# A change to a kernel

A Trainium2 kernel in raw Bass. Each change is traced through the code before it is run; then its result is given, and at the end why.

## The inputs

From the reference program:

~~~python
D_MODEL = 1024
BATCH = 1
SEQ = 512
DEPTH = 2
N_MIXERS = 3
HEAD_DIM = 64
DIFF_HEADS = D_MODEL // (2 * HEAD_DIM)
ATTN_QBLOCK = 128
DIL_HEADS = D_MODEL // HEAD_DIM
DIL_PATTERNS = ((128, 1), (512, 4), (2048, 16))
DIL_QBLOCK = 64
RWKV_HEADS = D_MODEL // HEAD_DIM
DECAY_LORA = 64
AAA_LORA = 64
GATE_LORA = 128
MEM_LEN = 256
XATT_HEADS = 4
D_FF = 2816
CONV_WIDTH = 3
ALPHA = (2 * DEPTH) ** 0.25
BETA = (8 * DEPTH) ** -0.25
LN_EPS = 1e-5
GN_EPS = 64e-5
NEG_INF = -1e30
N_A = len(range(0, DEPTH, N_MIXERS))
N_B = len(range(1, DEPTH, N_MIXERS))
N_C = len(range(2, DEPTH, N_MIXERS))
DEPTH_2 = 1
CHUNK = 64
GLA_HEADS = 4
GLA_DK = 64
GLA_DV = 128
GLA_GATE_RANK = 16
GLA_TAU = 16.0
ATT_HEADS = 8
ATT_DH = 64
IDX_HEADS = 8
IDX_DH = 32
TOPK_MAX = 256
Q_BLOCK = CHUNK
REL_BUCKETS = 32
REL_MAX_DIST = 128
N_GROUPS = 4
EXPERTS_PER_GROUP = 8
N_EXPERTS = N_GROUPS * EXPERTS_PER_GROUP
EXPERT_TOPK = 2
D_EXPERT = 128
EPS = 1e-6
GLA_QK_W = GLA_HEADS * GLA_DK
def setup_inputs(seed=0):
    out = dict(first_inputs(seed))
    for name, value in second_inputs(seed + 1).items():
        if name != "x":
            out[name + "_2"] = value
    return out
def setup_inputs(seed=0):
    import zlib
    import numpy as np
    out = dict(_drawn_inputs(seed))
    spreads = {}
    factors = {'diff_lambda': 5.7,
     'diff_subln': 3.174,
     'ffn_conv_b': 3.189,
     'g_gla_2': 10.674,
     'g_q_2': 8.0,
     'g_k_2': 8.0,
     'b_rg_2': 26.809,
     'b_re_2': 17.576,
     'rel_bias_2': 4.168,
     'g_ffn_2': 2.86}
    for name, (base, spread) in spreads.items():
        noise = np.random.default_rng([zlib.crc32(name.encode()), seed]).standard_normal(out[name].shape)
        drawn = base * np.exp(spread * noise) if base else spread * noise
        out[name] = jnp.asarray(drawn.astype(out[name].dtype))
    for name, factor in factors.items():
        out[name] = (out[name] * factor).astype(out[name].dtype)
    return out
~~~

## The kernel

This version passes the check below. Parts that the changes do not touch are left out, as marked.

~~~python
import math
from contextlib import ExitStack
import numpy as np
import concourse.bass as bass
from concourse import mybir
F32 = mybir.dt.float32
F32R = mybir.dt.float32r
I32 = mybir.dt.int32
ALU = mybir.AluOpType
ACT = mybir.ActivationFunctionType
AX_X = mybir.AxisListType.X
P = 128
T = 512
TT = T // P
D = 1024
KC = D // P
# ... lines 17 to 19 left out
UC = 256
# ... lines 21 to 28 left out
EXPERTS, GROUPS, PER_GROUP = 32, 4, 8
TILES = 7
# ... lines 31 to 55 left out
    def at(self):
        return slice(self.base, self.base + 1) if self.reg is None or self.step == 0 else bass.ds(self.v, 1)
def tables():
    f = np.float32
    eye = np.eye(P, dtype=f)
    half = np.zeros((P, P), f)
# ... lines 62 to 65 left out
    idx = np.tile(np.arange(PER_GROUP, dtype=f), 16)
    const = np.concatenate([eye, half, np.full((P, P), 1 / D, f), np.full((P, P), 1 / P, f), later, rep,
# ... lines 68 to 89 left out
    spare_rows = np.zeros((P, TILES, PER_GROUP + 1), f)
    spare_rows[:, :, PER_GROUP] = T + t[:, None] + P * np.arange(TILES)[None, :]
    return {"one_row": np.ones((1, T), f), "zeros": np.zeros((P, D), f), "spare_rows": spare_rows, "const": const, "route": route, "diff_bias": diff_bias.astype(f), "dil_bias": dil_bias,
            "inv_slope": inv_slope, "onehot": onehot}
def program(nc, a, out):
    with ExitStack() as ctx:
        base = (nc.sbuf_base + 31) // 32 * 32
        def at(name, kb, shape, dt=F32):
            return nc.alloc_sbuf_tensor_at(name, shape, dt, offset=base + int(kb * 1024))
        def sem(name):
            return ctx.enter_context(nc.semaphore(name))
# ... lines 101 to 103 left out
        raw = at("raw", 48, [P, 2, KC, UC])
        wh = at("wh", 64, [P, 2, KC, UC], F32R)
# ... lines 106 to 119 left out
        A0 = 146
# ... lines 121 to 145 left out
        x_v = at("x_v", A0 + 32, [P, 2, D])
# ... lines 147 to 169 left out
        e_tok = at("e_tok", A0 + 16, [P, TT, D])
# ... lines 171 to 174 left out
        m_tmp = at("m_tmp", A0 + 49, [P, TT, GROUPS, PER_GROUP])
        m_e = at("m_e", A0 + 49.5, [P, 5, TT, PER_GROUP])
        m_g = at("m_g", A0 + 50.25, [P, 16, TT])
        m_oh = at("m_oh", A0 + 50.5, [P, 3, TT, GROUPS])
        p_w = at("p_w", A0 + 50.75, [P, 192])
        p_row = at("p_row", A0 + 51.5, [P, TT], I32)
        p_group = at("p_group", A0 + 51.75, [P, 3], I32)
        e_cw = at("e_cw", A0 + 52, [P, TILES, PER_GROUP + 1])
        m_cw = at("m_cw", A0 + 52.5, [P, TT, PER_GROUP + 1])
        p_token = at("p_token", A0 + 52.75, [P, TILES], I32)
        e_sg = at("e_sg", A0 + 53, [P, 2, 2, P])
        e_hid = at("e_hid", A0 + 55, [P, 2, 2, P])
        e_rows = at("e_rows", A0, [P, 2, D])
        e_xh = at("e_xh", 16, [P, 2, KC, P], F32R)
        e_xl = at("e_xl", 24, [P, 2, KC, P], F32R)
        e_hh = at("e_hh", 32, [P, 2, PER_GROUP, P], F32R)
# ... lines 191 to 198 stand in the diff
        s_e3 = at("s_e3", A0 + 4, [P, 2, T])
        s_pt = at("s_pt", A0, [P, 2, T])
        s_z02 = at("s_z02", A0 + 54, [P, 2, T])
        gate_a = at("gate_a", A0 + 38, [P, KC, T])
        gate_b = at("gate_b", A0 + 14, [P, KC, T])
        gh = at("gh", 114, [P, TT, T], F32R)
        gl = at("gl", 122, [P, TT, T], F32R)
        sh = at("sh", 130, [P, TT, T], F32R)
        sl = at("sl", 138, [P, TT, T], F32R)
        s_z13 = (at("s_z13a", 136, [P, T]), at("s_z13b", 144, [P, T]))
        g_st = at("g_st", 130, [P, 2, 8, P])
        i_r = at("i_r", 142, [P, 2, T])
        ps = ctx.enter_context(nc.psum_tensor("ps", [P, 8, T], F32))
        flat = ps[:, :, :].rearrange("p b n -> p (b n)")
        sorted_x = nc.dram_tensor("sorted_x", [TILES * P, D], F32).ap()
        sorted_cw = nc.dram_tensor("sorted_cw", [TILES * P, PER_GROUP + 1], F32).ap()
        sorted_r = nc.dram_tensor("sorted_r", [TILES * P, D], F32).ap()
# ... lines 216 to 238 left out
        UNITS = 191
        raw_in = [sem("raw_in0"), sem("raw_in1")]
        hi_done, lo_done = sem("hi_done"), sem("lo_done")
        chunk_done = sem("chunk_done")
        drained = [sem("drained0"), sem("drained1")]
        rows_landed = [sem(f"rows_landed{n}") for n in range(4)]
        tables_in, p_in, m_in, lam_in, zs_out = (sem(n) for n in ("tables_in", "p_in", "m_in", "lam_in", "zs_out"))
        zc_out, mean_mm, keep_mm = sem("zc_out"), sem("mean_mm"), sem("keep_mm")
        z_line = sem("z_line")
        lam_step = sem("lam_step")
        xh_ready, xl_ready = sem("xh_ready"), sem("xl_ready")
        scaled, sq_done, acc_s_done, acc_q_done = sem("scaled"), sem("sq_done"), sem("acc_s_done"), sem("acc_q_done")
        stat_mm, ln_act, ln_dve = sem("stat_mm"), sem("ln_act"), sem("ln_dve")
        cent, nrm, z_ready = sem("cent"), sem("nrm"), sem("z_ready")
        d_qk, d_scored, d_negm, d_exp, d_rec, d_mix = (sem("d_" + n) for n in ("qk", "scored", "negm", "exp", "rec", "mix"))
        d_half, d_tr, d_ptr, d_pv, d_osb, d_st, d_ln, d_on, d_z = (
            sem("d_" + n) for n in ("half", "tr", "ptr", "pv", "osb", "st", "ln", "on", "z"))
        ah_ready, al_ready = sem("ah_ready"), sem("al_ready")
        lbias_in = sem("lbias_in")
        l_qk, l_scored, l_negm, l_exp, l_rec, l_mix, l_tr, l_ptr, l_pv, l_ah, l_al = (
            sem("l_" + n) for n in ("qk", "scored", "negm", "exp", "rec", "mix", "tr", "ptr", "pv", "ah", "al"))
        mh_done, ml_done = sem("mh_done"), sem("ml_done")
        x_qk, x_max, x_negm, x_exp, x_rec, x_mix, x_tr, x_ptr, x_pv, x_ah, x_al = (
            sem("x_" + n) for n in ("qk", "max", "negm", "exp", "rec", "mix", "tr", "ptr", "pv", "ah", "al"))
        sm_done, wi_tr, wi_s, i_qk, i_relu, i_acc, i_cut, i_mask, i_edge = (
            sem(n) for n in ("sm_done", "wi_tr", "wi_s", "i_qk", "i_relu", "i_acc", "i_cut",
                             "i_mask", "i_edge"))
        wa_in, g_mm, g_abs, g_la, g_ex, g_kd, g_state, g_o, g_sq, g_st_mm, g_ln, g_n, g_y, \
            g_hh, g_ll = (sem(n) for n in ("wa_in", "g_mm", "g_abs", "g_la", "g_ex", "g_kd",
                                           "g_state", "g_o", "g_sq", "g_st_mm", "g_ln", "g_n", "g_y", "g_hh",
                                           "g_ll"))
        q_sq, q_mm, q_ln, q_n = (sem("q_" + n) for n in ("sq", "mm", "ln", "n"))
        lines_in = [sem("lines_in0"), sem("lines_in1")]
        gated = sem("gated")
        s_bm, s_qk, s_scored, s_negm, s_exp, s_rec, s_mix, s_tr, s_ptr, s_pv, s_hh, s_ll = (
            sem("s_" + n) for n in ("bm", "qk", "scored", "negm", "exp", "rec", "mix", "tr", "ptr", "pv", "hh", "ll"))
# ... lines 275 to 281 stand in the diff
        r_in = [sem("r_in0"), sem("r_in1")]
        o_out = [sem("o_out0"), sem("o_out1")]
        f_cd, f_left, f_gd, f_hh, f_hl = (sem("f_" + n) for n in ("c", "left", "g", "hh", "hl"))
        NORM_AT = [(n + 1, 3 * n + 3) for n in range(6)] + [(6, 20), (8, 22)]
        MEAN, SQUARE, VAR, RSTD = 4, 5, 6, 7
        MIXED = 7
        def dil_units(pg, j):
            first = 6 + 9 * (pg // 2) + 4 * (pg % 2) + j
            if pg < DIL_H // 2 - 1 and j < 3:
                return [(Lin(U_ATT[1] + first), pg + 1, j, None)]
            if pg >= DIL_H // 2 - 2:
                return []
            group = pg // 2 + 1
            if pg % 2 == 0:
                return [(Lin(U_ATT[1] + first), None, 0, group)]
            return [(Lin(U_ATT[1] + first + k), None, k + 1, group) for k in range(2)]
# ... lines 298 to 309 left out
        def s_e(n, hd):
            return s_e012[:, n % 4, hd] if n % 4 < 3 else s_e3[:, hd]
        def s_z(p, hd):
            return s_z13[hd][:] if p % 2 else s_z02[:, hd]
        def i_m(i, a, b):
            row = P * (i * (i + 1) // 2)
            return i_mask_of[:, row + a:row + b]
        HIDDEN, DOWN = 0, 1
        PAIRS = PER_GROUP // 2
        EXPERT_PAIRS = TILES * PAIRS
        EXPERT_UNITS = []
        for g in range(EXPERT_PAIRS + 2):
            if g < EXPERT_PAIRS:
                EXPERT_UNITS += [(HIDDEN, g, half) for half in range(2)]
# ... lines 324 to 329 stand in the diff
                return [(tile + 1, q - 1)]
            return []
        def hidden_bank(g):
            return ps[:, (0, 1, 7)[g % 3]]
        def gates_and_ups(g):
            return hidden_bank(g).rearrange("p (e s n) -> p s e n", e=2, s=2)
        def turned_after(v):
            turned = []
            for back in (1, 2):
                if v >= back:
                    kind, g, half = EXPERT_UNITS[v - back]
                    if kind == HIDDEN and half == 1 and (back == 1) == (g == EXPERT_PAIRS - 1):
                        turned.append(g)
            return turned
# ... lines 344 to 350 left out
        def emptied(eng, u):
            eng.wait_ge(drained[slot_of(u)], (u.half() * 2 + 2).v)
        def over(eng, u0, n, body, peel=2):
# ... lines 354 to 357 left out
            if pairs > 1:
                with eng.Fori(0, pairs) as i:
# ... lines 360 to 368 left out
        def _(sp):
            def load(u, *parts):
# ... lines 371 to 373 left out
                for dst, src in parts:
                    sp.dma_start(dst(s), src).then_inc(raw_in[s], 16)
            def square(u, w, col, k0=0, kcs=KC):
# ... lines 377 to 379 left out
                load(u, (lambda s: raw[:, s, 0:h, :], w3[:, k0:k0 + h, cols]),
                     (lambda s: raw[:, s, h:kcs, :], w3[:, k0 + h:k0 + kcs, cols]))
            def pair(u, w, c0, c1):
                w3 = w.rearrange("(k p) n -> p k n", p=P)
                load(u, (lambda s: raw[:, s, :, 0:P], w3[:, :, bass.ds(c0, P)]),
                     (lambda s: raw[:, s, :, P:UC], w3[:, :, bass.ds(c1, P)]))
# ... lines 386 to 389 left out
            square(Lin(1), qkv, D)
# ... lines 391 to 396 left out
            def diff_unit(u):
                square(Lin(u), qkv, u // 3 * UC + u % 3 * D)
# ... lines 399 to 401 left out
            def after_attention(layer, w_o):
# ... lines 403 to 405 left out
                sp.dma_start(memory_in[:], a["mem"]).then_inc(m_in, 16)
# ... lines 407 to 425 left out
            def dil_load(u, pg, p, group):
                if group is None:
                    pair(u, lqkv, 3 * p * D + pg * P, (3 * p + 1) * D + pg * P)
                else:
                    square(u, lqkv, (3 * p + 2) * D + group * UC)
            sp.wait_ge(x_ptr, TT)
            sp.dma_start(l_bias[:], a["dil_bias"]).then_inc(lbias_in, 16)
            sp.dma_start(inv_slope, a["inv_slope"]).then_inc(lbias_in, 16)
# ... lines 434 to 442 left out
            load(Lin(U_SM), (lambda s: raw[:, s, :, 0:40], w3[:, :, C_KI:C_KI + 40]),
                 (lambda s: raw[:, s, :, 64:80], w3[:, :, C_AL:C_AL + 16]))
# ... lines 445 to 459 left out
            for n, (u, col) in enumerate(((U_QB, C_QB), (U_KB, C_KB), (U_VB, C_VB))):
# ... lines 461 to 476 left out
            line_bias(2)
            square(Lin(U_GB), w_in, C_GB)
            line_bias(3)
            for k in range(1, 4):
                square(Lin(U_GB + k), w_in, C_GB + k * UC)
            br_g = a["w_br_gla_2"][0].rearrange("(k p) n -> p k n", p=P)
            br_s = a["w_br_att_2"][0].rearrange("(k p) n -> p k n", p=P)
            over(sp, U_BR, KC, lambda u, k: load(
                u, (lambda s: raw[:, s, 0:4, 0:P], br_g[:, :, bass.ds((k * P).v, P)]),
                (lambda s: raw[:, s, 4:8, 0:P], br_s[:, :, bass.ds((k * P).v, P)])))
            over(sp, U_OUT, 4, lambda u, k: square(u, a["w_out_2"][0], (k * UC).v))
            w_gate = a["w_gate_2"][0].rearrange("e (p k) n -> p e k n", k=KC)
            w_up = a["w_up_2"][0].rearrange("e (p k) n -> p e k n", k=KC)
# ... lines 490 to 503 stand in the diff
                if tile >= 2:
                    sp.wait_ge(e_xtr, 2 * (tile - 1))
                sp.dma_start(e_rows[:, tile % 2, :], sorted_x[tile * P:(tile + 1) * P, :]
                             ).then_inc(lines_in[tile % 2], 16)
            def residual_rows(tile):
                if tile >= 2:
                    sp.wait_ge(y_sb, tile - 1)
                sp.dma_start(e_res[:, tile % 2, :], sorted_r[tile * P:(tile + 1) * P, :]).then_inc(r_in[tile % 2], 16)
            sp.wait_ge(chunk_done, 2 * U_OUT)
            sp.wait_ge(b_sum, KC)
            expert_weights(0, 0)
            expert_weights(1, 0)
            sp.dma_start(m_rb[:, 0:EXPERTS], a["b_re_2"].to_broadcast([P, EXPERTS])).then_inc(route_in, 16)
            sp.dma_start(m_rb[:, EXPERTS:36], a["b_rg_2"].to_broadcast([P, GROUPS])).then_inc(route_in, 16)
            load(Lin(U_RT),
                 (lambda s: raw[:, s, :, 0:EXPERTS], a["w_re_2"][0].rearrange("(k p) n -> p k n", p=P)),
                 (lambda s: raw[:, s, :, EXPERTS:36], a["w_rg_2"][0].rearrange("(k p) n -> p k n", p=P)))
            sp.wait_ge(lo_done, U_RT)
            expert_weights(2, 0)
            sp.wait_ge(z_ready, KC * 8)
# ... lines 524 to 532 stand in the diff
            over_group = [sp.value_load(p_group[0:1, n:n + 1], min_val=0, max_val=GROUPS - 1)
# ... lines 534 to 543 stand in the diff
                    expert_weights(v, tile if tile < GROUPS else over_group[tile - GROUPS])
        @block.gpsimd
# ... lines 546 to 554 stand in the diff
                assert (last - first) % 2 == 0 and first % 2 == 0
                with pool.Fori(0, (last - first) // 2) as i:
                    low(Lin(first, 2, i), n)
                    low(Lin(first + 1, 2, i), n)
            lows(0, U_GA + 2)
            for n in range(SHARED_STEPS):
                p, i = n // TT, n % TT
                w, z0 = P * (i + 1), ZC - P * i
                if i == 0:
                    pool.wait_ge(lines_in[p % 2], 32 * (p // 2) + 32)
                if n == 0:
                    pool.wait_ge(i_mask, TT)
                    pool.wait_ge(g_ll, TT)
                for hd in range(2):
# ... lines 569 to 576 left out
            lows(U_OUT, UNITS - 1)
            low(Lin(UNITS - 1))
# ... lines 579 to 587 left out
            for t in range(TT):
                pool.wait_ge(x_row, t + 1)
                pool.indirect_dma_start(sorted_r, bass.IndirectOffsetOnAxis(ap=p_row[:, t:t + 1], axis=0),
                                        x_tok[t][:], None).then_inc(r_sent, 16)
            pool.wait_ge(p_step, 21)
            for tile in range(TILES):
                pool.wait_ge(y_sb, tile + 1)
                pool.indirect_dma_start(out, bass.IndirectOffsetOnAxis(ap=p_token[:, tile:tile + 1], axis=0),
                                        e_y[:, tile % 2, :], None).then_inc(o_out[tile % 2], 16)
            for b in range(2):
                pool.wait_ge(o_out[b], 16 * ((TILES + 1 - b) // 2))
        @block.scalar
        def _(act):
            def high(u, n=UC):
                s = slot_of(u)
                if u.step == 0 and u.base >= UNITS:
                    return
# ... lines 605 to 611 stand in the diff
                act.wait_ge(chunk_done, (u * 2 + (j + 1)).v)
            def copy_half(u, j, dst, func=ACT.Copy, scale=1.0):
                done(u, j)
                act.activation(dst(j), bank(j), func, scale=scale).then_inc(drained[slot_of(u)], 1)
            def copy_out(u, dst, func=ACT.Copy, scale=1.0):
                copy_half(u, 0, dst, func, scale)
                high(u + 2)
                copy_half(u, 1, dst, func, scale)
            def exp_and_ln():
                act.preload_act_table_set("natural_log_exp_and_others")
            exp_and_ln()
            for c in range(KC):
                act.wait_ge(rows_landed[c // 2], 16)
                act.activation(xh[:, c], X[:, c], ACT.Copy).then_inc(xh_ready, 1)
# ... lines 626 to 631 left out
            act.activation(subln8, par[:, 0, R_SUBLN:R_SUBLN + 1], ACT.Copy, scale=1 - LAMBDA_INIT)
            def bias_line():
                act.wait_ge(z_line, 2)
                for j in range(2):
                    act.activation(zline[:, j * T:(j + 1) * T], ps[0:8, 5 + j], ACT.Copy).then_inc(z_line, 1)
# ... lines 637 to 650 left out
            def diff_copy(n):
# ... lines 652 to 655 left out
                act.activation(d_pt[:, h % 2, :, i * P:(i + 1) * P],
                               ps[:, 6 + n % 2].rearrange("p (k q) -> p k q", k=TT), ACT.Copy).then_inc(d_ptr, 1)
            def diff_head(h, stage):
                if stage == 0:
# ... lines 660 to 662 left out
                    act.activation(d_o[:], ps[:, 2], ACT.Copy).then_inc(d_osb, 1)
# ... lines 664 to 671 left out
                else:
                    act.wait_ge(d_on, h + 1)
                    act.activation(ps[:, 3], t2[:, 0], ACT.Copy, scale=subln8).then_inc(d_z, 1)
                    act.wait_ge(d_z, h + 1)
                    act.activation(ah[:, h], ps[:, 3], ACT.Copy).then_inc(ah_ready, 1)
            def diff_step(n):
# ... lines 678 to 689 left out
                for stage, after in enumerate((6, 7, 9)):
# ... lines 691 to 705 left out
            def dil_project(u, pg, p, group):
                if group is None:
# ... lines 708 to 720 left out
            def dil_copy(n, turn):
# ... lines 722 to 724 left out
                act.activation(l_pt[:, n % 2, turn], ps[:, flip_bank(n, turn)], ACT.Copy).then_inc(l_ptr, 1)
            def dil_high(pg):
                act.wait_ge(l_pv, TT * pg + TT)
                act.activation(ah[:, pg], ps[:, 2], ACT.Copy).then_inc(l_ah, 1)
            def dil_step(n, units):
# ... lines 730 to 743 left out
                for k, (u, pg, p, group) in enumerate(units):
                    if k == 0 and group is None:
# ... lines 746 to 750 left out
                    if group is None:
# ... lines 752 to 754 left out
            def norm(n, g_row, b_row=None, keep=False, memory=None):
# ... lines 756 to 771 left out
                for c in range(KC):
# ... lines 773 to 778 left out
                    if b_row is None:
                        act.activation(z, t2[:, c % 2], ACT.Copy, scale=par[:, 0, g_row + c:g_row + c + 1]
# ... lines 781 to 790 left out
                    else:
                        act.activation(xh[:, c], z, ACT.Copy).then_inc(xh_ready, 1)
# ... lines 793 to 818 left out
            def memory(layer):
                for b in range(4):
                    act.wait_ge(m_in, 16 * layer + 16)
                    act.activation(mh[:, 2 * b:2 * b + 2, :], memory_in[:, 2 * b:2 * b + 2, :], ACT.Copy
                                   ).then_inc(mh_done, 1)
            def after_attention(layer):
# ... lines 825 to 840 left out
                def memory_unit(k):
                    u = Lin(u0 + k)
                    if k < 4:
                        done(u, 0)
                        act.activation(x_k[:, 2 * k], bank(0)[:, 0:M], ACT.Copy).then_inc(drained[slot_of(u)], 1)
                    done(u, 1)
                    high(u + 2)
                    if k < 4:
                        act.activation(x_k[:, 2 * k + 1], bank(1)[:, 0:M], ACT.Copy).then_inc(drained[slot_of(u)], 1)
# ... lines 850 to 852 left out
                def queries(u, k):
                    for j in range(2):
# ... lines 855 to 857 left out
                        act.activation(x_q[:, (k * 2 + j).at(), :], ps[:, j:j + 1],
                                       ACT.Copy).then_inc(drained[slot_of(u)], 1)
                over(act, U_MQ[layer], 4, queries)
                for i in range(TT + 2):
# ... lines 862 to 871 left out
                    if i >= 2:
# ... lines 873 to 875 left out
                        act.activation(x_pt[:, :, (i - 2) * P:(i - 1) * P],
                                       flat[:, s:s + 1024].rearrange("p (k q) -> p k q", k=8), ACT.Copy
                                       ).then_inc(x_ptr, 1)
                for c in range(KC):
                    act.wait_ge(x_pv, KC * layer + c + 1)
                    act.activation(ah[:, c], ps[:, 4 + c % 4], ACT.Copy).then_inc(x_ah, 1)
# ... lines 882 to 884 left out
                for part, width in enumerate(HIDDEN_PARTS):
                    def hidden(u, k):
# ... lines 887 to 896 left out
                        act.activation(ah[:, k.at(), :], f_y[:, b:b + 1], ACT.Copy).then_inc(f_hh, 1)
# ... lines 898 to 907 left out
            act.wait_ge(lbias_in, 32)
            for unit in dil_first():
                dil_project(*unit)
            for n, (pg, j) in enumerate(DIL_STEPS):
# ... lines 912 to 918 left out
            def unit(u, dst, func=ACT.Copy, scale=1.0):
# ... lines 920 to 925 left out
            act.activation(sm_t[0:80, :], ps[0:80, 0, :], ACT.Copy).then_inc(sm_done, 1)
            done(Lin(U_SM), 1)
            high(Lin(U_SM + 2))
            act.activation(i_k[:], ps[:, 1], ACT.Copy).then_inc(drained[s], 1)
            act.sem_inc(drained[s], 1)
            act.wait_ge(wi_tr, 1)
            act.activation(wi_row, ps[:, 4, 0:32].rearrange("p (t n) -> p t n", t=TT), ACT.Copy, scale=1 / 16
# ... lines 933 to 942 left out
            for k in range(2):
                u = Lin(U_VA + k)
                for j in range(2):
# ... lines 946 to 948 left out
                    act.activation(g_v[:, 2 * j:2 * j + 2, k * UC:(k + 1) * UC],
                                   bank(j).rearrange("p (t n) -> p t n", t=2), ACT.Copy
# ... lines 951 to 972 left out
            def gla_squares(h):
# ... lines 974 to 976 left out
                act.activation(zz[:, h % 2], ps[:, 4 + h], ACT.Copy).then_inc(g_sq, 1)
# ... lines 978 to 987 left out
            def gla_high(h):
                act.wait_ge(g_y, h + 1)
                act.activation(gh[:, h], zz[:, h % 2], ACT.Copy).then_inc(g_hh, 1)
# ... lines 991 to 1002 left out
            def shared_values(k, j):
                u = Lin(U_VB + k)
                done(u, j)
                act.activation(s_v[:, 2 * j:2 * j + 2, k * UC:(k + 1) * UC],
                               bank(2 * k + j).rearrange("p (t n) -> p t n", t=2), ACT.Copy
# ... lines 1008 to 1034 left out
            def shared_copy(n, hd):
# ... lines 1036 to 1039 left out
                act.activation(s_pt[:, hd, 0:w], ps[:, 6 + hd, 0:w], ACT.Copy).then_inc(s_ptr, 1)
            def gate_raw(u, k, j):
# ... lines 1042 to 1047 left out
                act.activation(dst, bank(j), ACT.Copy).then_inc(drained[slot_of(u)], 1)
# ... lines 1049 to 1056 left out
            for n in range(SHARED_STEPS + 2):
# ... lines 1058 to 1062 left out
                if n >= TT + 2 and n % TT == 2:
                    p = n // TT - 1
                    act.wait_ge(s_pv, TT * p + TT)
                    act.activation(sh[:, p], ps[:, 2 + p % 2], ACT.Copy).then_inc(s_hh, 1)
# ... lines 1067 to 1069 left out
            act.activation(sh[:, 3], ps[:, 3], ACT.Copy).then_inc(s_hh, 1)
# ... lines 1071 to 1074 left out
                    act.activation(raw_gate, raw_gate, ACT.Sigmoid).then_inc(gated, 1)
            for k in range(1, 4):
                gate(Lin(U_GB + k), k)
                gate_late(k - 1)
            gate_late(3)
            gate_late(4)
            def branch(u, k, n=P):
                done(u, 1)
                high(u + 2, n)
                act.wait_ge(b_sum, (k + 1).v)
                act.activation(xh[:, k.at(), :], zz[:, k.base % 2:k.base % 2 + 1, :], ACT.Copy).then_inc(xh_ready, 1)
            over(act, U_BR, KC - 2, branch)
            for k in range(KC - 2, KC):
                branch(Lin(U_BR + k), Lin(k), UC)
# ... lines 1089 to 1098 stand in the diff
            done(Lin(U_RT), 0)
            act.activation(rt_t[:], ps[0:36, 0, :], ACT.Copy).then_inc(r_act, 1)
            for t in range(TT):
                act.wait_ge(p_mm, t + 1)
                b = (4, 6, 2, 4)[t]
                act.activation(e_tok[:, t, :], ps[:, b:b + 2].rearrange("p b n -> p (b n)"), ACT.Copy).then_inc(r_act, 1)
            for t in range(TT):
                act.wait_ge(x_turn, t + 1)
                b = (6, 2, 4, 6)[t]
                act.activation(x_tok[t][:], ps[:, b:b + 2].rearrange("p b n -> p (b n)"), ACT.Copy).then_inc(x_row, 1)
            act.wait_ge(r_step, 6)
            act.activation(m_oh[:, 2], m_oh[:, 1], ACT.Exp).then_inc(r_act, 1)
            act.wait_ge(r_step, 20)
            act.activation(m_g[:, 7], m_g[:, 6], ACT.Exp).then_inc(r_act, 1)
            expert_high(2)
            act.wait_ge(chunk_done, 2 * UNITS)
            expert_high(3)
            def take_turn(tile, half):
                act.wait_ge(e_xtr, 2 * tile + half + 1)
                act.activation(e_xh[:, tile % 2, 4 * half:4 * half + 4], ps[:, 6].rearrange("p (c q) -> p c q", q=P),
                               ACT.Copy).then_inc(e_xhi, 1)
            def hidden_silu(g):
                if g >= 2:
                    act.wait_ge(e_prod, 2 * (g - 1))
# ... lines 1123 to 1128 stand in the diff
                take_turn(*turn)
            for v in range(1, len(EXPERT_UNITS) + 1):
                kind, g, half = EXPERT_UNITS[v - 1]
                act.wait_ge(e_done, v)
                if kind == HIDDEN and half == 1:
                    hidden_silu(g)
                for turned in turned_after(v - 1):
                    hidden_high(turned)
                for turn in turns_after(kind, g, half):
                    take_turn(*turn)
                if v + 3 < len(EXPERT_UNITS):
                    expert_high(v + 3)
        @block.vector
        def _(dve):
# ... lines 1143 to 1151 left out
            for c in range(KC):
                dve.wait_ge(xh_ready, c + 1)
                dve.tensor_tensor(xl[:, c], X[:, c], xh[:, c].bitcast(F32), ALU.subtract).then_inc(xl_ready, 1)
# ... lines 1155 to 1161 left out
            dve.tensor_tensor(neglam, lam_e[:, 1:2], lam_e[:, 0:1], ALU.subtract).then_inc(lam_step, 1)
            own(lam_step, 6)
            dve.tensor_scalar(neglam, neglam, LAMBDA_INIT, None, ALU.subtract).then_inc(lam_step, 1)
# ... lines 1165 to 1195 left out
            def diff_step(n):
# ... lines 1197 to 1208 left out
                if n >= 10 and (n - 10) % TT == 0:
                    h = (n - 10) // TT
                    dve.wait_ge(ah_ready, h + 1)
                    dve.tensor_tensor(al[:, h], ps[:, 3], ah[:, h].bitcast(F32), ALU.subtract).then_inc(al_ready, 1)
# ... lines 1213 to 1216 left out
            def dil_values(u, p, group):
                for j in range(2):
                    done(u, j)
                    dve.tensor_copy(l_v[:, group % 2, p, 2 * j:2 * j + 2, :], bank(j).rearrange("p (t n) -> p t n", t=2)
# ... lines 1221 to 1242 left out
            def dil_low(pg):
                dve.wait_ge(l_ah, pg + 1)
                dve.tensor_tensor(al[:, pg], ps[:, 2], ah[:, pg].bitcast(F32), ALU.subtract).then_inc(l_al, 1)
            def dil_step(n, units):
# ... lines 1247 to 1253 left out
                for u, pg, p, group in units:
                    if group is not None:
                        dil_values(u, p, group)
# ... lines 1257 to 1297 left out
            def norm(n, rms=False, keep=False):
                event, on_act = NORM_AT[n]
                def centre(c):
                    dve.tensor_tensor(X[:, c], X[:, c], ps[:, MEAN], ALU.subtract).then_inc(cent, 1)
# ... lines 1302 to 1311 left out
                for c in range(KC + 1):
# ... lines 1313 to 1321 left out
                    if e >= 0 and not keep:
                        dve.wait_ge(xh_ready, KC * event + e + 1)
                        dve.tensor_tensor(xl[:, e], e_z[:, e] if n == 7 else ps[:, 2 + e % 2], xh[:, e].bitcast(F32),
                                          ALU.subtract).then_inc(xl_ready, 1)
            def after_attention(layer):
# ... lines 1327 to 1332 left out
                for b in range(4):
                    dve.wait_ge(mh_done, 4 * layer + b + 1)
                    dve.tensor_tensor(ml[:, 2 * b:2 * b + 2, :], memory_in[:, 2 * b:2 * b + 2, :],
                                      mh[:, 2 * b:2 * b + 2, :].bitcast(F32), ALU.subtract).then_inc(ml_done, 1)
# ... lines 1337 to 1366 left out
                for c in range(KC):
                    dve.wait_ge(x_ah, KC * layer + c + 1)
                    dve.tensor_tensor(al[:, c], ps[:, 4 + c % 4], ah[:, c].bitcast(F32), ALU.subtract).then_inc(x_al, 1)
# ... lines 1370 to 1373 left out
                for part, width in enumerate(HIDDEN_PARTS):
                    def hidden(u, k):
# ... lines 1376 to 1390 left out
                        dve.tensor_tensor(al[:, k.at(), :], f_y[:, b:b + 1], ah[:, k.at(), :].bitcast(F32), ALU.subtract
# ... lines 1392 to 1400 left out
            for u, pg, p, group in dil_first():
                if group is not None:
                    dil_values(u, p, group)
            for n, (pg, j) in enumerate(DIL_STEPS):
# ... lines 1405 to 1443 left out
            for j in range(2):
                dve.wait_ge(g_abs, 5 + j)
                dve.scalar_tensor_tensor(out=g_a[:, 2 * j:2 * j + 2, :], in0=ps[:, 4 + j].rearrange("p (t n) -> p t n", t=2),
                                         scalar=0.0, in1=g_d[:, 2 * j:2 * j + 2, :], op0=ALU.min, op1=ALU.subtract
# ... lines 1448 to 1471 left out
            def gla_low(h):
                dve.wait_ge(g_hh, h + 1)
                dve.tensor_tensor(gl[:, h], zz[:, h % 2], gh[:, h].bitcast(F32), ALU.subtract).then_inc(g_ll, 1)
            for first in (0, 2):
                for h in (first, first + 1):
                    gla_scale(h)
                gla_low(first)
                gla_low(first + 1)
# ... lines 1480 to 1501 left out
            def shared_low(p):
                dve.wait_ge(s_hh, p + 1)
                dve.tensor_tensor(sl[:, p], ps[:, 2 + p % 2], sh[:, p].bitcast(F32), ALU.subtract).then_inc(s_ll, 1)
# ... lines 1505 to 1513 left out
            def branch(u, k):
                s, b = slot_of(u), k.base % 2
                if k.step == 0 and k.base == 0:
                    dve.wait_ge(gated, KC + 2)
                for j in range(2):
                    done(u, j)
                    dve.tensor_tensor(t2[:, j:j + 1], (gate_a, gate_b)[j][:, k.at(), :],
                                      ps[:, j:j + 1], ALU.mult).then_inc(drained[s], 1)
                own(drained[s], u.half() * 2 + 2)
                dve.tensor_tensor(zz[:, b], t2[:, 0], t2[:, 1], ALU.add).then_inc(b_sum, 1)
                dve.wait_ge(xh_ready, (k + (KC * MIXED + 1)).v)
                dve.tensor_tensor(xl[:, k.at(), :], zz[:, b:b + 1], xh[:, k.at(), :].bitcast(F32), ALU.subtract
                                  ).then_inc(xl_ready, 1)
            over(dve, U_BR, KC, branch)
            dve.memset(ps[:, 3], 0.0).then_inc(acc_q_done, 1)
# ... lines 1529 to 1535 stand in the diff
                    expert_low(k - 1)
            norm(7, rms=True)
            dve.wait_ge(route_in, 16 * (1 + 2 * TILES) + 48)
            done(Lin(U_RT), 1)
            dve.tensor_tensor(m_lg[:], bank(1)[:, 0:TT * 36].rearrange("p (t n) -> p t n", t=TT),
                              m_rb[:].unsqueeze(1).to_broadcast([P, TT, 36]), ALU.add).then_inc(drained[U_RT % 2], 1)
            own(drained[U_RT % 2], U_RT + 1)
            dve.sem_inc(drained[U_RT % 2], 1)
            idx = idx8.rearrange("p (t n) -> p t n", n=PER_GROUP)[:, 0:TT, :]
            groups = m_lg[:, :, EXPERTS:36]
            def over_last(x, n):
                return x.unsqueeze(2).to_broadcast([P, TT, n])
            def first_of(value, hot, best, low, n, at_step):
# ... lines 1549 to 1614 left out
            dve.tensor_tensor(m_oh[:, 1], groups, over_last(m_g[:, 0], GROUPS), ALU.subtract).then_inc(r_step, 1)
            logits = m_lg[:, :, 0:EXPERTS].rearrange("p t (g e) -> p t g e", g=GROUPS)
            hot4 = g_hot.unsqueeze(3).to_broadcast([P, TT, GROUPS, PER_GROUP])
# ... lines 1618 to 1620 left out
            first_of(m_e[:, 0], m_e[:, 1], m_g[:, 4], m_g[:, 1], PER_GROUP, 8)
# ... lines 1622 to 1624 left out
            first_of(m_e[:, 2], m_e[:, 3], m_g[:, 5], m_g[:, 1], PER_GROUP, 14)
            own(r_step, 19)
            dve.tensor_tensor(m_g[:, 6], m_g[:, 5], m_g[:, 4], ALU.subtract).then_inc(r_step, 1)
# ... lines 1628 to 1640 left out
            for n, share in ((1, 10), (3, 11)):
                dve.tensor_tensor(m_e[:, n], m_e[:, n], over_last(m_g[:, share], PER_GROUP), ALU.mult).then_inc(r_step, 1)
            dve.tensor_copy(m_cw[:, :, PER_GROUP], consts[:, 48:48 + TT]).then_inc(r_step, 1)
            own(r_step, 28)
            dve.tensor_tensor(m_cw[:, :, 0:PER_GROUP], m_e[:, 1], m_e[:, 3], ALU.add).then_inc(r_step, 1)
            expert_low(2)
            expert_low(3)
            def sorted_low(tile, half):
                dve.wait_ge(e_xhi, 2 * tile + half + 1)
                c = slice(4 * half, 4 * half + 4)
                dve.tensor_tensor(e_xl[:, tile % 2, c], ps[:, 6].rearrange("p (c q) -> p c q", q=P),
                                  e_xh[:, tile % 2, c].bitcast(F32), ALU.subtract).then_inc(e_xlo, 1)
            def hidden_product(g):
                tile, q = g // PAIRS, g % PAIRS
                if g == 0:
                    dve.wait_ge(cw_in, 16)
                    dve.tensor_copy(p_token[:], e_cw[:, :, PER_GROUP]).then_inc(p_step, 1)
# ... lines 1658 to 1664 left out
            def hidden_low(g):
                two = slice(g % PAIRS * 2, g % PAIRS * 2 + 2)
                dve.wait_ge(e_hhi, g + 1)
                dve.tensor_tensor(e_hl[:, g // PAIRS % 2, two], ps[:, 4 + g % 2, 0:2 * P].rearrange("p (e n) -> p e n", e=2),
                                  e_hh[:, g // PAIRS % 2, two].bitcast(F32), ALU.subtract).then_inc(e_hlo, 1)
# ... lines 1670 to 1679 left out
            for v in range(1, len(EXPERT_UNITS) + 1):
                kind, g, half = EXPERT_UNITS[v - 1]
                if kind == HIDDEN and half == 1:
# ... lines 1683 to 1685 left out
                for turn in turns_after(kind, g, half):
                    sorted_low(*turn)
                if kind == DOWN and g % PAIRS == PAIRS - 1:
                    result_rows(v, g // PAIRS)
                if v + 3 < len(EXPERT_UNITS):
                    expert_low(v + 3)
        @block.tensor
        def _(pe):
# ... lines 1694 to 1702 left out
            def triple(dst, stat_h, stat_l, mov_h, mov_l, first, last):
                pe.matmul(dst, stat_h, mov_h, start=first, stop=False)
                pe.matmul(dst, stat_l, mov_h, start=False, stop=False)
                return pe.matmul(dst, stat_h, mov_l, start=False, stop=last)
            def columns(u, hi, lo, kcs=KC, width=T, ready=None, count=2):
                s = begin(u)
                def product(j, kc):
# ... lines 1710 to 1712 left out
                    mm = triple(ps[:, j, 0:width], wh[:, s, kc, cols], wl[:, s, kc, cols],
# ... lines 1714 to 1729 left out
            def rows_of(u, s, t, hi, lo, halves=1, bank=0):
# ... lines 1731 to 1734 left out
                for kc in range(KC):
                    mm = triple(ps[:, bank + j, side * UC:(side + 1) * UC],
                                hi[:, kc, t * P:(t + 1) * P], lo[:, kc, t * P:(t + 1) * P], wh[:, s, kc], wl[:, s, kc],
# ... lines 1738 to 1740 left out
            def quarter(u, group, q):
# ... lines 1742 to 1744 left out
                if group is not None:
# ... lines 1746 to 1751 left out
                for kc in range(4 * (q % 2), 4 * (q % 2) + 4):
                    mm = triple(ps[:, j], wh[:, s, kc, cols], wl[:, s, kc, cols], xh[:, kc], xl[:, kc],
# ... lines 1754 to 1842 left out
            def dil_mix(n):
                pg, j = n // TT, n % TT
                group = pg // 2 % 2
# ... lines 1846 to 1848 left out
                for k in range(6):
                    for hd in range(2):
                        cols = slice(64 * (2 * (pg % 2) + hd), 64 * (2 * (pg % 2) + hd) + 64)
                        value = l_v[:, group, 0, k, cols] if k < TT else l_v[:, group, k - 3, j, cols]
# ... lines 1853 to 1857 left out
            def dil_step(n, units):
                dil_scores(n)
                for q in range(TT):
                    if units:
                        u, _, _, group = units[0]
                        quarter(u, group, q)
                    if n >= 2 and q < 3:
                        dil_flip(n - 2, q)
                for u, _, _, group in units[1:]:
                    for q in range(TT):
                        quarter(u, group, q)
                if n >= 2:
                    dil_mix(n - 2)
            def dilated(ready):
                for unit, (u, _, _, group) in enumerate(dil_first()):
                    if group is None:
# ... lines 1874 to 1878 left out
                for n, (pg, j) in enumerate(DIL_STEPS):
# ... lines 1880 to 1894 left out
            def after_attention(layer):
# ... lines 1896 to 1908 left out
                first = split_ready(n0 + 1)
                over(pe, U_MQ[layer], 4, lambda u, k: columns(u, xh, xl, ready=first if k.base == 0 else None))
# ... lines 1911 to 1945 left out
                for part, width in enumerate(HIDDEN_PARTS):
                    first = split_ready(n0 + 2) if part == 0 else None
                    over(pe, u0, width, lambda u, k: columns(u, xh, xl, ready=first if k.base == 0 else None))
# ... lines 1949 to 2095 left out
            def branch(u, k):
                s = begin(u)
                for j, (hi, lo) in enumerate(((gh, gl), (sh, sl))):
                    for kc in range(4):
                        if kc == 0:
                            free(u, j)
                        mm = triple(ps[:, j], wh[:, s, 4 * j + kc, 0:P], wl[:, s, 4 * j + kc, 0:P],
# ... lines 2103 to 2105 left out
            first = split_ready(MIXED)
            over(pe, U_OUT, 4, lambda u, k: columns(u, xh, xl, ready=first if k.base == 0 else None))
# ... lines 2108 to 2127 left out
            pe.wait_ge(route_in, 16 * (1 + 2 * TILES) + 48)
# ... lines 2129 to 2131 left out
            def ranks(first, n):
                return ps[:, 0, first * GROUPS:(first + n) * GROUPS].rearrange("p (t g) -> p t g", g=GROUPS)
# ... lines 2134 to 2139 left out
            for t in range(TT):
# ... lines 2141 to 2146 left out
                tr.then_inc(x_turn, 1)
# ... lines 2148 to 2155 left out
            def hidden(v, g, half):
                m, tile = v % 4, g // PAIRS
                by_k = [w[m][:].rearrange("p (s k n) -> p k s n", s=4, k=4) for w in (e_wh, e_wl)]
                pe.wait_ge(e_lo, v + 1)
                if g % PAIRS == 0:
# ... lines 2161 to 2170 left out
            def down(v, g):
                m, tile, q = v % 4, g // PAIRS, g % PAIRS
                pe.wait_ge(e_lo, v + 1)
# ... lines 2174 to 2176 left out
                for part in range(2):
                    for e in range(2):
                        cols = slice(e * D + part * T, e * D + (part + 1) * T)
                        mm = triple(ps[:, 2 + part], e_hh[:, tile % 2, 2 * q + e], e_hl[:, tile % 2, 2 * q + e],
                                    e_wh[m][:, cols], e_wl[m][:, cols], q == 0 and e == 0, q == PAIRS - 1 and e == 1)
# ... lines 2182 to 2192 left out
            for v, (kind, g, half) in enumerate(EXPERT_UNITS):
                if kind == HIDDEN:
# ... lines 2195 to 2199 left out
                for turn in turns_after(kind, g, half):
# ... lines 2201 to 2219 left out
def kernel(**inputs):
# ... lines 2221 to 2229 left out
    for name, value in host.items():
        arrays[f"in_{name}"] = value
        aps[name] = nc.dram_tensor(f"in_{name}", value.shape, mybir.dt.from_np(value.dtype), kind="ExternalInput").ap()
    out = nc.dram_tensor("out", (T + TILES * P, D), F32, kind="ExternalOutput").ap()
    program(nc, aps, out)
    result = run_bass_kernel_spmd(nc, [arrays], core_ids=[0])
    return result.results[0]["out"][0:T].reshape(1, T, D)
~~~

## The check

Each version is built for the chip and then run in the instruction-level simulator with its race detector on. The run must end, and the outputs must be finite and agree with the reference within bounds. A version can fail by a data race, a semaphore race, a deadlock, NaN or inf, wrong values, a read of memory that it has not written, or a refusal by the build. The simulator fills memory that was never written with NaN and refuses most reads of bytes that still belong to an earlier tile.

## Change 1, to the kernel above

~~~diff
--- before.py
+++ after.py
@@ -191,8 +191,8 @@
         e_hl = at("e_hl", 40, [P, 2, PER_GROUP, P], F32R)
         e_y = at("e_y", 102, [P, 2, D])
         e_res = at("e_res", 0, [P, 2, D])
-        x_tok = [at(f"x_tok{n}", kb, [P, D]) for n, kb in enumerate((102, 106, A0 + 8, A0 + 12))]
-        e_raw = [at(f"e_raw{n}", kb, [P, 2 * D]) for n, kb in enumerate((114, 138, 56, 48))]
+        x_tok = [at(f"x_tok{n}", kb, [P, D]) for n, kb in enumerate((102, 106, 36, 44))]
+        e_raw = [at(f"e_raw{n}", kb, [P, 2 * D]) for n, kb in enumerate((114, 138, 56, 48, 8, A0 + 8, A0 + 16, A0 + 24))]
         e_wh = [at(f"e_wh{n}", kb, [P, 2 * D], F32R) for n, kb in enumerate((122, A0 + 32, 72, 64))]
         e_wl = [at(f"e_wl{n}", kb, [P, 2 * D], F32R) for n, kb in enumerate((130, A0 + 40, 88, 80))]
         s_e012 = at("s_e012", 102, [P, 3, 2, T])
@@ -275,7 +275,7 @@
         b_sum = sem("b_sum")
         route_in, r_step, r_act, p_mm, p_step = (sem(n) for n in ("route_in", "r_step", "r_act", "p_mm", "p_step"))
         x_sent, cw_sent, cw_in = (sem(n) for n in ("x_sent", "cw_sent", "cw_in"))
-        e_in = [sem(f"e_in{n}") for n in range(4)]
+        e_in = [sem(f"e_in{n}") for n in range(4)] + [raw_in[0], raw_in[1], lbias_in, m_in]
         e_hi, e_lo, e_done, e_xtr, e_xhi, e_xlo, e_silu, e_prod, e_htr, e_hhi, e_hlo = (
             sem("e_" + n) for n in ("hi", "lo", "done", "xtr", "xhi", "xlo", "silu", "prod", "htr", "hhi", "hlo"))
         y_sb, x_turn, x_row, r_sent = (sem(n) for n in ("y_sb", "x_turn", "x_row", "r_sent"))
@@ -324,6 +324,10 @@
             if g >= 2:
                 EXPERT_UNITS.append((DOWN, g - 2, 0))
         TURNS = [(tile, half) for tile in range(TILES) for half in range(2)]
+        RAWS = len(e_raw)
+        WEIGHTS_BEFORE = (0, 0, 0, 0, (UNITS + 1) // 2 * 32, UNITS // 2 * 32, 32, 32)
+        def weights_in(eng, v):
+            eng.wait_ge(e_in[v % RAWS], WEIGHTS_BEFORE[v % RAWS] + 32 * (v // RAWS) + 32)
         def turns_after(kind, g, half):
             tile, q = g // PAIRS, g % PAIRS
             if kind == HIDDEN and q in (1, 2) and half == 1 and tile < TILES - 1:
@@ -490,14 +494,14 @@
             w_down = a["w_down_2"][0].rearrange("e p n -> p e n")
             def expert_weights(v, group):
                 kind, g, half = EXPERT_UNITS[v]
-                m, first = v % 4, group * PER_GROUP + g % PAIRS * 2
+                m, first = v % RAWS, group * PER_GROUP + g % PAIRS * 2
                 if kind == HIDDEN:
                     to = e_raw[m][:].rearrange("p (e s k n) -> p s e k n", e=2, s=2, k=4)
                     parts = [(to[:, n], w[:, bass.ds(first, 2), 4 * half:4 * half + 4, :]) for n, w in enumerate((w_gate, w_up))]
                 else:
                     parts = [(e_raw[m][:, k * D:(k + 1) * D], w_down[:, bass.ds(first + k, 1), :]) for k in range(2)]
-                if v >= 4:
-                    sp.wait_ge(e_lo, v - 3)
+                if v >= RAWS:
+                    sp.wait_ge(e_lo, v - RAWS + 1)
                 for dst, src in parts:
                     sp.dma_start(dst, src).then_inc(e_in[m], 16)
             def sorted_rows(tile):
@@ -524,9 +528,14 @@
             sp.dma_start(route[:], a["route"]).then_inc(route_in, 16)
             sp.wait_ge(lo_done, U_RT + 1)
             expert_weights(3, 0)
+            sp.wait_ge(x_turn, TT)
+            for v in range(4, 6):
+                expert_weights(v, 0)
             sp.wait_ge(x_sent, 16 * TT)
             for tile in range(2):
                 sorted_rows(tile)
+            for v in range(6, 12):
+                expert_weights(v, 0)
             sp.wait_ge(cw_sent, 16 * TT)
             sp.dma_start(e_cw[:], sorted_cw.rearrange("(s p) e -> p s e", p=P)).then_inc(cw_in, 16)
             sp.wait_ge(p_step, 20)
@@ -534,10 +543,10 @@
                           for n in range(TILES - GROUPS)]
             for v, (kind, g, half) in enumerate(EXPERT_UNITS):
                 tile = g // PAIRS
-                if v >= 4:
-                    if kind == HIDDEN and g % PAIRS == 0 and half == 0 and 1 <= tile < TILES - 1:
+                if v >= 12:
+                    if kind == HIDDEN and g % PAIRS == 1 and half == 0 and 1 <= tile < TILES - 1:
                         sorted_rows(tile + 1)
-                    if kind == HIDDEN and g % PAIRS == 2 and half == 1:
+                    if kind == DOWN and g % PAIRS == 1:
                         if tile == 0:
                             sp.wait_ge(r_sent, 16 * TT)
                         residual_rows(tile)
@@ -546,9 +555,10 @@
         def _(pool):
             def low(u, n=UC):
                 s = slot_of(u)
-                pool.wait_ge(hi_done, (u + 1).v)
+                pool.wait_ge(hi_done, (u * 2 + 1).v)
                 pool.tensor_tensor(wl[:, s, 0:4, 0:n], raw[:, s, 0:4, 0:n], wh[:, s, 0:4, 0:n].bitcast(F32),
                                    ALU.subtract)
+                pool.wait_ge(hi_done, (u * 2 + 2).v)
                 pool.tensor_tensor(wl[:, s, 4:8, 0:n], raw[:, s, 4:8, 0:n], wh[:, s, 4:8, 0:n].bitcast(F32),
                                    ALU.subtract).then_inc(lo_done, 1)
             def lows(first, last, n=UC):
@@ -605,7 +615,8 @@
                 act.wait_ge(raw_in[s], (u.half() * 32 + 32).v)
                 if u.base >= 2:
                     act.wait_ge(chunk_done, (u * 2 + -2).v)
-                act.activation(wh[:, s, :, 0:n], raw[:, s, :, 0:n], ACT.Copy).then_inc(hi_done, 1)
+                act.activation(wh[:, s, 0:4, 0:n], raw[:, s, 0:4, 0:n], ACT.Copy).then_inc(hi_done, 1)
+                act.activation(wh[:, s, 4:8, 0:n], raw[:, s, 4:8, 0:n], ACT.Copy).then_inc(hi_done, 1)
             def bank(j):
                 return ps[:, j]
             def done(u, j):
@@ -1089,10 +1100,10 @@
             exp_and_ln()
             def expert_high(v):
                 m = v % 4
-                act.wait_ge(e_in[m], 32 * (v // 4) + 32)
+                weights_in(act, v)
                 if v >= 4:
                     act.wait_ge(e_done, v - 3)
-                act.activation(e_wh[m][:], e_raw[m][:], ACT.Copy).then_inc(e_hi, 1)
+                act.activation(e_wh[m][:], e_raw[v % RAWS][:], ACT.Copy).then_inc(e_hi, 1)
             residual(U_OUT, 7, expert_high)
             norm(7, R_GFFN)
             s = U_RT % 2
@@ -1123,6 +1134,8 @@
                 act.activation(e_sg[:, g % 2], gates_and_ups(g)[:, 0], ACT.Silu).then_inc(e_silu, 1)
             def hidden_high(g):
                 act.wait_ge(e_htr, g + 1)
+                if g == PAIRS:
+                    act.wait_ge(r_sent, 16 * TT)
                 act.activation(e_hh[:, g // PAIRS % 2, g % PAIRS * 2:g % PAIRS * 2 + 2],
                                ps[:, 4 + g % 2, 0:2 * P].rearrange("p (e n) -> p e n", e=2), ACT.Copy).then_inc(e_hhi, 1)
             for turn in TURNS[0:2]:
@@ -1529,7 +1542,7 @@
             def expert_low(v):
                 m = v % 4
                 dve.wait_ge(e_hi, v + 1)
-                dve.tensor_tensor(e_wl[m][:], e_raw[m][:], e_wh[m][:].bitcast(F32), ALU.subtract).then_inc(e_lo, 1)
+                dve.tensor_tensor(e_wl[m][:], e_raw[v % RAWS][:], e_wh[m][:].bitcast(F32), ALU.subtract).then_inc(e_lo, 1)
             for k in range(4):
                 update(Lin(U_OUT + k), Lin(k), None, 7)
                 if 1 <= k <= 2:
~~~

### Trace

1. Hunks in order.
- Buffers: `x_tok[2]`, `x_tok[3]` move from A0+8, A0+12 to 36, 44. `e_raw` grows from 4 to 8 buffers of 8 KiB: new ones at 8, A0+8, A0+16, A0+24.
- Semaphores: `e_in[4..7]` reuse `raw_in[0]`, `raw_in[1]`, `lbias_in`, `m_in`.
- `RAWS`, `WEIGHTS_BEFORE`, `weights_in` are new.
- `expert_weights` uses `v % RAWS` and waits `e_lo` at `v - RAWS + 1`.
- SP prologue: weights 4, 5 follow `x_turn`, and weights 6 to 11 follow the first sorted rows.
- SP loop: the guard becomes `v >= 12`. `sorted_rows` fires at hidden q 1, and `residual_rows` at DOWN q 1.
- Pool `low` and ACT `high`: `hi_done` now counts two per unit.
- `expert_high`/`expert_low` read `e_raw[v % RAWS]`.
- `hidden_high` gains a wait on `r_sent` at g = PAIRS.

2. Does `x_tok` at 36 and 44 meet live data? `e_hh` is [P, 2, 8, 128] fp32, 8 KiB at 32, so its slot 1 is 36 to 40. `e_hl` slot 1 is 44 to 48. Slot 1 is first written for tile 1, at g = 4. ACT then runs `if g == PAIRS: act.wait_ge(r_sent, 16 * TT)`, which needs all four indirect DMAs out of `x_tok` landed. `hidden_low` waits `e_hhi` g+1 after that, so `e_hl` slot 1 is covered too. ACT fills `x_tok` only after `x_turn` t+1. What held 36 to 48 before is declared in left-out lines.

3. Do the new raw buffers overwrite anything live? `e_raw[6]` and `e_raw[7]` cover A0+16 to A0+32, exactly `e_tok`. They load after `sp.wait_ge(x_sent, 16 * TT)`, which drains its reads. `e_raw[5]` covers A0+8 to A0+16; `e_rows` ends at A0+8 and `x_tok` has left. `e_raw[4]` covers 8 to 16 and loads after `x_turn` reaches TT; `e_res` ends at 8. The printed lines show no conflict.

4. Are the starting counts right? With UNITS = 191, the even slot served 96 units at 32 each, 3072 = `(UNITS + 1) // 2 * 32`. The odd slot served 95, 3040 = `UNITS // 2 * 32`. `lbias_in` received two 16s in the printed lines, 32. `m_in` receives 16 per layer, and the wait `16 * layer + 16` gives 32 after two layers. For v = 4 the wait is 3072 + 0 + 32, and for v = 12 it is 3072 + 32 + 32. These match the two DMAs per unit in the loader.

5. Does the split conversion hold? Unit u yields `hi_done` 2u+1 and 2u+2 from two activations on ACT, a strict FIFO queue. Pool waits 2u+1 before half 0:4 and 2u+2 before half 4:8. At u = 0 these are 1 and 2; at u = 190, 381 and 382. The reuse of `wh` and `wl` is still held by `chunk_done` 2u-2 before the first activation. No stale wait on `hi_done` is printed.

6. Reuse of the eight raw buffers: v = 8 waits `e_lo` 1 and v = 11 waits `e_lo` 4. `expert_low(0)` to `expert_low(3)` all precede the expert loop on DVE, and `expert_low(3)` stands before `hidden_product`, which waits `cw_in`. SP therefore does not block in the prologue because of its `e_lo` waits. The last unit likewise waits on a lowering eight units back.

7. The SP loop needs the unit numbers. The build of `EXPERT_UNITS` gives:
- g 0: v 0, 1.
- g 1: v 2, 3.
- g 2: v 4, 5, then DOWN 0 at v 6.
- g 3: v 7, 8, then DOWN 1 at v 9.
- g 4: v 10, 11, then DOWN 2 at v 12.

Generally, while hidden units remain, hidden g is at v 3g-2 and 3g-1, and DOWN g is at v 3g+6.

8. Does `sorted_rows` still arrive in time? For tile 1, hidden g = 5 half 0 is v = 13, past the guard. It loads tile 2 after `e_xtr` 2. The turn for tile 2 half 0 follows hidden g = 5 half 1, v = 14, whose own weights SP issues later. Tiles 0 and 1 were loaded in the prologue. For tile 5, g = 21 is v = 61 and loads tile 6. All seven tiles are loaded.

9. Does `residual_rows` run for every tile? Its condition is `if kind == DOWN and g % PAIRS == 1:` inside `if v >= 12:`. Tile 0 has g = 1, which is v = 9, below 12. Tile 1 has g = 5, v = 21; tile 2 has g = 9, v = 33. The old place for tile 0 was hidden g = 2 half 1, v = 5, which passed the guard of 4. The prologue loads weights 6 to 11 through `expert_weights` alone and never calls `residual_rows`. Both SP hunks are contiguous, so no hidden line makes the call. `residual_rows(0)` is never issued, and the branch `if tile == 0` with its `r_sent` wait is dead.

10. What follows? `r_in[0]` should get its first 16 from tile 0. The only later contributors are tiles 2, 4 and 6. `residual_rows(2)` first runs `sp.wait_ge(y_sb, tile - 1)`, that is `y_sb` 1, which stands for tile 0's result. DVE calls `result_rows(v, 0)` after DOWN g = 3, v = 15. Its body is left out, but it produces the rows of `e_y` from `e_res`, and `r_in` is the semaphore that announces them. With `r_in[0]` at 0, that wait has no increment available: tile 2's load needs `y_sb` 1, and `y_sb` 1 needs tile 0's residual. DVE stops there, `e_lo` stops, SP stops in a weight load, and PE and Pool stop behind them.

11. Could tile 1's load satisfy it? It increments `r_in[1]`, the other semaphore. The missing `r_sent` wait on SP before tile 1's read of `sorted_r` is also notable, though ACT's wait at g = 4 precedes v = 21's load: that load waits `e_lo` 14, lowering v = 13, and ACT converts it in order after `hidden_high(4)` only if that was traced earlier. ACT's `expert_high(13)` comes in the iteration v = 10, while `hidden_high(4)` comes in the iteration of hidden g = 5, v = 15 of that loop. The order is thus not proven by this path, a possible race on DRAM.

12. Weighing: the race on `sorted_r` depends on how late the four scatters land, and they are issued well before v = 21. The lost load of tile 0 is certain on every schedule and blocks DVE at the first result. Without the wait in the left-out body, DVE would instead read rows of `e_res` that were never loaded. The forecast is a hang.

Verdict before the run: it deadlocks (chance of passing: 3 in 100).

### Result

The version failed with a data race.

~~~text
RaceCondition: Single-core race (core 0)
READ(sorted_r) without proper synchronization with prior op WRITE(sorted_r) that updates r_sent to 16, but this READ only waited on r_sent >= 0. Both are SDMA packets (numbered per (queue, engine) ring, over the whole run, in the order their producers registered them): prior is packet #8 on SWDGE queue 0 (qPoolDynamic) engine 0; current is packets on HWDGE queue of SP (qSPDynamicHW) engines 0,1,2,3,4,5,6,7,8,9,10,11,12,13,14,15 (#479 on engine 0): different DMA queues, and nothing but a waited semaphore orders packets across queues. Remedy: wait the earlier DMA's semaphore before issuing the l [cut]
Prior Instruction I-1686 :  PL DMACopy out=[dt.float32@sorted_r_set:[[1024, 896], [1, 1024]]] in=[dt.float32@x_tok0_140_set:[[1024, 128], [1, 1024]], dt.int32@p_row_126_set:[[4, 128], [1, 1]], R[Pool_last_index_1684]] queue=qPoolDynamic mode=Copy oob_is_err=True cce_op=AluOpType.bypass single_packet=False ant_dge_precooked=False  update:S[r_sent]+=16
Current Instruction I-1079 :  SP DMACopy out=[dt.float32@e_res_139_set+1024:[[2048, 128], [1, 1024]]] in=[dt.float32@sorted_r_set+131072:[[1024, 128], [1, 1024]]] queue=qSPDynamicHW mode=Copy oob_is_err=True cce_op=AluOpType.bypass single_packet=False ant_dge_precooked=True  update:S[r_in1]+=16
~~~

## Trying a fix

Steps 9 and 11 found it: the `v >= 12` guard skips `residual_rows(0)` and its wait, so tile 1 (offset 131072, `r_in1`) reads `sorted_r` with `r_sent` >= 0; the message's end is cut. Separately, units 10, 11 are tile 1, yet the prologue loads group 0.

~~~diff
--- before.py
+++ after.py
@@ -536,5 +536,5 @@
                 sorted_rows(tile)
             for v in range(6, 12):
-                expert_weights(v, 0)
+                expert_weights(v, EXPERT_UNITS[v][1] // PAIRS)
             sp.wait_ge(cw_sent, 16 * TT)
             sp.dma_start(e_cw[:], sorted_cw.rearrange("(s p) e -> p s e", p=P)).then_inc(cw_in, 16)
@@ -547,8 +547,9 @@
                     if kind == HIDDEN and g % PAIRS == 1 and half == 0 and 1 <= tile < TILES - 1:
                         sorted_rows(tile + 1)
-                    if kind == DOWN and g % PAIRS == 1:
-                        if tile == 0:
-                            sp.wait_ge(r_sent, 16 * TT)
-                        residual_rows(tile)
+                if kind == DOWN and g % PAIRS == 1:
+                    if tile == 0:
+                        sp.wait_ge(r_sent, 16 * TT)
+                    residual_rows(tile)
+                if v >= 12:
                     expert_weights(v, tile if tile < GROUPS else over_group[tile - GROUPS])
         @block.gpsimd
~~~

At v = 9 SP now waits for `r_sent` 64 and loads tile 0, so every later read of `sorted_r` follows on the same queue of instructions, and `r_in[0]` gets its first 16. Units 10 and 11 take group 1. The scatters need only `x_row` and earlier steps, so no cycle is visible. Left-out waits in `result_rows` and the later use of the moved buffers remain the risk. Chance of passing: 85 in 100.

The patched version passed the check.

The run confirms that the version with both hunks passes; it was not run on a chip. The patch cures the fault: `residual_rows(0)` and its `r_sent` wait run at v = 9. SP holds the weight loads from v = 12 until the scatters have landed, and the eight raw buffers stay. No run tested the group hunk alone. That the scatters need only `x_row` and earlier steps was partly a guess, since Pool lines before them are left out.

## Why change 1 failed

The rule, as the message puts it, is that nothing but a waited semaphore orders packets across queues; the Trainium skill's DMA page gives the completion semaphore as the ordering a kernel author has. Before the change, tile 0's wait at v = 5 passed the guard of 4 and stood before every later read of `sorted_r` on SP. In the failing version that wait never runs, so a chip can read rows that have not landed (not run).

The second fault has its own rule: a unit's weights belong to the group of its tile, `tile if tile < GROUPS`, as the loop has it. Loads moved out of the loop must keep that argument.

The trace in hindsight. Step 9 found the cause, the skipped tile 0 call and its dead `r_sent` wait. Step 11 then went wrong. It took tile 1's load to follow `e_lo` 14, but `residual_rows(tile)` runs before the weight load of v = 21, so only v = 20's wait for 13 has passed. It also placed `hidden_high(4)` one iteration late, in 15: `turned_after` puts it in iteration 14, still after `expert_high(12)` in iteration 9. ACT's wait does not order the read, so "possible" was too weak.

Step 12 ranked the hang first without counting who gets there. It also made the race depend on how late the scatters land, but the detector reported the missing wait, whatever the timing. DVE calls `result_rows` for tile 0 in its iteration 16, after `expert_low(18)`, when `e_lo` can be 19. SP needs 13, so it can issue the racing read despite that stall. The hang rests on the left-out body of `result_rows` and was not seen in any run.

The general numbers of step 7 for hidden units hold only from g = 2; its own list puts g = 1 at v 2 and 3.

No step visited the group in `for v in range(6, 12):` with `expert_weights(v, 0)`. Units v = 10 and 11 are g = 4, tile 1, which the loop would give group 1. Wrong values would be likely, but no run showed them.

To carry over. When a load is moved behind a changed unit test and a start guard, compute the first unit that passes both. If the skipped call carried a one-time semaphore wait, check what orders the next read, and whether it is reached before any hang.
